# A change to a kernel

A Trainium2 kernel in raw Bass. Each change is traced through the code before it is run; then its result is given, and at the end why.

## The inputs

From the reference program:

~~~python
D_MODEL = 1024
BATCH = 1
SEQ = 2048
DEPTH = 1
DEC_BATCH = 8
DEC_SEQ = 4
PAST_LEN = 16384
PAGE_SIZE = 128
N_META = 16
D_MIX = D_MODEL
D_POOL = D_MIX // 2
D_REC = D_MIX - D_POOL
POOL_WINDOWS = (2, 4, 8, 16)
N_POOL_GROUPS = len(POOL_WINDOWS)
POOL_GROUP = D_POOL // N_POOL_GROUPS
POOL_BUF = max(POOL_WINDOWS) - 1
REC_HEAD_F = 128
N_REC_HEADS = D_REC // REC_HEAD_F
REC_HEAD_I = D_REC // N_REC_HEADS
REC_CHUNK = 64
D_FF = 2816
CONV_W = 3
D_IN = D_POOL + 4 * D_REC
EPS = 1e-6
kernel_name = 'hymba_pool_hgrn2_convffn_step'
_drawn_inputs = setup_inputs
def setup_inputs(seed: int = 0) -> dict:
    key = jax.random.key(seed)
    ks = jax.random.split(key, 21)
    nrm = lambda k, shape, s: jax.random.normal(k, shape, jnp.float32) * s
    return {
        'x_prompt': nrm(ks[0], (BATCH, SEQ, D_MODEL), 1.0),
        'x_sample': nrm(ks[1], (DEC_BATCH, DEC_SEQ, D_MODEL), 1.0),
        'state_pool': nrm(ks[2], (DEPTH, DEC_BATCH, POOL_BUF, D_POOL), 1.0),
        'state_rec': nrm(ks[3], (DEPTH, DEC_BATCH, N_REC_HEADS, REC_HEAD_F, REC_HEAD_I), 0.3),
        'state_conv': nrm(ks[4], (DEPTH, DEC_BATCH, CONV_W - 1, D_FF), 1.0),
        'meta_tokens': nrm(ks[5], (N_META, D_MODEL), 1.0),
        'norm1_g': 1.0 + nrm(ks[6], (DEPTH, D_MODEL), 0.02),
        'w_in': nrm(ks[7], (DEPTH, D_MODEL, D_IN), D_MODEL ** -0.5),
        'w_pool': nrm(ks[8], (DEPTH, N_POOL_GROUPS, POOL_GROUP, POOL_GROUP), POOL_GROUP ** -0.5),
        'pool_scale': 1.0 + nrm(ks[9], (DEPTH, D_POOL), 0.02),
        'lb_raw': nrm(ks[10], (DEPTH, D_REC), 0.1),
        'rec_norm_g': 1.0 + nrm(ks[11], (DEPTH, REC_HEAD_I), 0.02),
        'w_out': nrm(ks[12], (DEPTH, D_MIX, D_MODEL), D_MIX ** -0.5),
        'norm2_g': 1.0 + nrm(ks[13], (DEPTH, D_MODEL), 0.02),
        'w_a': nrm(ks[14], (DEPTH, D_MODEL, D_FF), D_MODEL ** -0.5),
        'w_b': nrm(ks[15], (DEPTH, D_MODEL, D_FF), D_MODEL ** -0.5),
        'conv_w': nrm(ks[16], (DEPTH, CONV_W, D_FF), CONV_W ** -0.5),
        'conv_b': nrm(ks[17], (DEPTH, D_FF), 0.01),
        'w_down': nrm(ks[18], (DEPTH, D_FF, D_MODEL), D_FF ** -0.5),
        'final_g': 1.0 + nrm(ks[19], (D_MODEL,), 0.02),
    }
def setup_inputs(seed=0):
    import zlib
    import numpy as np
    out = dict(_drawn_inputs(seed))
    spreads = {}
    factors = {'meta_tokens': 4.452,
     'pool_scale': 5.268,
     'rec_norm_g': 6.982,
     'norm2_g': 2.751,
     'conv_b': 8.0,
     'final_g': 2.843}
    for name, (base, spread) in spreads.items():
        noise = np.random.default_rng([zlib.crc32(name.encode()), seed]).standard_normal(out[name].shape)
        drawn = base * np.exp(spread * noise) if base else spread * noise
        out[name] = __import__('jax').numpy.asarray(drawn.astype(out[name].dtype))
    for name, factor in factors.items():
        out[name] = (out[name] * factor).astype(out[name].dtype)
    return out
~~~

## The kernel

This version passes the check below. Parts that the changes do not touch are left out, as marked.

~~~python
from contextlib import ExitStack, contextmanager
import numpy as np
import concourse.bass as bass
from concourse import mybir
F32 = mybir.dt.float32
F32R = mybir.dt.float32r
ALU = mybir.AluOpType
ACT = mybir.ActivationFunctionType
P = 128
D_MODEL = 1024
SEQ = 2048
DEC_BATCH = 8
DEC_SEQ = 4
N_META = 16
D_POOL = 512
POOL_BUF = 15
HEADS = 4
D_FF = 2816
EPS = 1e-6
Q_SCALE = float(P) ** -0.5
WINDOWS = (2, 4, 8, 16)
SAMPLES = DEC_BATCH * DEC_SEQ
HEAD = N_META + SAMPLES
SEQS = 1 + DEC_BATCH
# ... lines 25 to 27 left out
WIDE = HEAD + BLOCK
# ... lines 29 to 34 left out
HEAD_LEVELS = 4
EXT = POOL_BUF + N_META
# ... lines 37 to 49 left out
C_SEQ = C_HMASK + (1 + HEAD_LEVELS) * HEAD
C_COUNT = C_SEQ + SEQS
C_TWICE = C_COUNT + len(WINDOWS) * N_META
C_END = C_TWICE + HEAD
V_CONV_W, V_CONV_B, V_N1, V_N2, V_LB, V_SCALE, V_GN, V_END = 0, 66, 88, 96, 104, 108, 112, 113
def shape_tables():
# ... lines 56 to 60 left out
    t[:, C_MASK:C_MASK + P] = np.eye(P) * Q_SCALE
    for n in range(LEVELS):
        t[:, C_MASK + (n + 1) * P:C_MASK + (n + 2) * P] = level(2 ** n) * Q_SCALE
    reset = np.ones(WIDE, np.float32)
    reset[0] = 0
    reset[N_META:HEAD:DEC_SEQ] = 0
    reset[HEAD::P] = 0
    t[:, C_RESET:C_RESET + WIDE] = reset
    t[:HEAD, C_HMASK:C_HMASK + HEAD] = np.eye(HEAD) * Q_SCALE
    for n in range(HEAD_LEVELS):
        m = level(2 ** n)[:HEAD, :HEAD] * Q_SCALE
        if 2 ** n >= DEC_SEQ:
            m[:, N_META:] = 0
        t[:HEAD, C_HMASK + (n + 1) * HEAD:C_HMASK + (n + 2) * HEAD] = m
    t[:N_META, C_SEQ] = 1
    for n in range(DEC_BATCH):
        t[N_META + n * DEC_SEQ:N_META + (n + 1) * DEC_SEQ, C_SEQ + 1 + n] = 1
    for g, w in enumerate(WINDOWS):
        t[:, C_COUNT + g * N_META:C_COUNT + (g + 1) * N_META] = 1.0 / np.minimum(np.arange(N_META) + 1, w)
# ... lines 80 to 82 left out
class Order:
    def __init__(self, engine, sem):
        self.engine, self.sem, self.base, self.n = engine, sem, 0, 0
    def mark(self, instruction):
        instruction.then_inc(self.sem, 1)
        self.n += 1
    def settle(self):
        self.engine.wait_ge(self.sem, self.base + self.n)
# ... lines 91 to 98 left out
def trunk_step(nc, x_prompt, x_sample, state_pool, state_rec, state_conv, meta_tokens, vectors, w_in, w_pool,
               w_out, w_a, w_b, w_down, final_g, tables,
               y_prompt, y_sample, pool_prompt, rec_prompt, conv_prompt, pool_sample, rec_sample, conv_sample):
    with ExitStack() as ctx:
        def sb(name, shape, dt=F32):
            return ctx.enter_context(nc.sbuf_tensor(name, shape, dt))
        def sem(name):
            return ctx.enter_context(nc.semaphore(name))
# ... lines 107 to 137 left out
        arena = sb("arena", [P, 24956])
        ps = ctx.enter_context(nc.psum_tensor("ps", [P, 8, 512], F32))
# ... lines 140 to 143 left out
        hmasks = tab[0:HEAD, C_HMASK:C_HMASK + (1 + HEAD_LEVELS) * HEAD]
        gain = [vec[:, V_N1:V_N1 + KD], vec[:, V_N2:V_N2 + KD]]
        def part(at, *shape):
            n = int(np.prod(shape))
            v = arena[:, at:at + n]
            if len(shape) == 2:
                return v.rearrange("p (a b) -> p a b", a=shape[0])
            if len(shape) == 3:
                return v.rearrange("p (a b c) -> p a b c", a=shape[0], b=shape[1])
            return v
# ... lines 154 to 158 left out
        q_t = part(0, HEADS, WIDE)
        k_t = part(2240, HEADS, WIDE)
        g_t = part(4480, HEADS, WIDE)
        o_tok = part(6720, TILES + 1, 512)
        gate_t = g_t
        v_tok = part(9280, TILES + 1, 512)
        f_u = part(11840, 2, WIDE)
        f_low = part(12960, 2, WIDE)
        f_r = part(14080, 2, WIDE)
        f_one = part(19008, 2, WIDE)
        f_lb = part(20128, 2, WIDE)
        m_lv = [part(11840, LEVELS, BLOCK), part(15424, LEVELS, BLOCK)]
        dec = part(19008, 2, BLOCK)
        yg = part(11840, TILES, 512)
        hyg = part(13888, HEADS * HEAD)
        u_sum = part(23902, 2, POOL_BUF + BLOCK)
        a_all = part(20062, (1 + LEVELS) * P)
        a_sum = part(21086, 4 * P)
        kd_tok = part(21598, 2, P)
        kd = part(21854, 2, BLOCK)
        qe = part(22878, 2, BLOCK)
        hu_ext = part(15424, SEQS, EXT)
        hu_sum = part(15703, 2, SEQS * EXT)
# ... lines 182 to 195 stand in the diff
        conv = part(13348, 2, BLOCK)
        gelu = part(14372, 2, BLOCK)
        ha_ext = part(15396, 2, SEQS * (2 + N_META))
        hconv = part(15720, 2, SEQS * N_META)
        conv_rows = part(16008, D_FF)
        conv_in = part(18824, FT, 2 * DEC_BATCH)
        conv_out = part(19176, FT, 2 * DEC_BATCH)
        last_rows = part(0, D_POOL)
        ab_rows = part(20062, 2, 2 * P)
        w_loaded = [sem(f"w_loaded{s}") for s in range(4)]
        split_stored = [sem(f"split_stored{s}") for s in range(4)]
# ... lines 207 to 213 stand in the diff
        dve_order, act_order = sem("dve_order"), sem("act_order")
        setup_t, vec_ready, lb_exp, setup_done = sem("setup_t"), sem("vec_ready"), sem("lb_exp"), sem("setup_done")
        squared, hsquared, var_ready, guess_ready = sem("squared"), sem("hsquared"), sem("var_ready"), sem("guess_ready")
        xn_ready, hxn_ready, xt_done, hxt_done = sem("xn_ready"), sem("hxn_ready"), sem("xt_done"), sem("hxt_done")
        t32_ready, ht32_ready, h_hi_ready, hh_hi_ready = (
            sem("t32_ready"), sem("ht32_ready"), sem("h_hi_ready"), sem("hh_hi_ready"))
        h_ready, hh_ready = sem("h_ready"), sem("hh_ready")
        f_taken, f_exp, f_ln, g_ready = sem("f_taken"), sem("f_exp"), sem("f_ln"), sem("g_ready")
        q_taken, u_taken, v_taken = sem("q_taken"), sem("u_taken"), sem("v_taken")
        gate_taken, gate_ready, yg_ready, hyg_ready = sem("gate_taken"), sem("gate_ready"), sem("yg_ready"), sem("hyg_ready")
        pooled_ready, pool_done, pool_hi, pool_taken = (
            sem("pooled_ready"), sem("pool_done"), sem("pool_hi"), sem("pool_taken"))
        pool_in_t, pool_in_taken, u_rows_t, u_rows_ready = (
            sem("pool_in_t"), sem("pool_in_taken"), sem("u_rows_t"), sem("u_rows_ready"))
        dec_ready, dec_exp, kd_ready, eg_ready, qe_ready, lv_ready = (
            sem("dec_ready"), sem("dec_exp"), sem("kd_ready"), sem("eg_ready"), sem("qe_ready"), sem("lv_ready"))
# ... lines 230 to 233 left out
        hdec_ready, hdec_exp, hops_ready, ha_done, hat_ready = (
            sem("hdec_ready"), sem("hdec_exp"), sem("hops_ready"), sem("ha_done"), sem("hat_ready"))
        hkdt_done, hkdt_ready, hof_done, hof_ready, ho_done, ho_squared, ho_taken = (
            sem("hkdt_done"), sem("hkdt_ready"), sem("hof_done"), sem("hof_ready"), sem("ho_done"),
            sem("ho_squared"), sem("ho_taken"))
        v_seq_ready, hs_done, hs_ready, rec_stored = (
            sem("v_seq_ready"), sem("hs_done"), sem("hs_ready"), sem("rec_stored"))
# ... lines 241 to 273 left out
        def exponents(engine, out, g, half, size):
            o = out[:, 0:size].rearrange("p (n t) -> p n t", t=2 * half)
            gg = g[:, 0:size].rearrange("p (n t) -> p n t", t=2 * half)
            bb = gg[:, :, half - 1:half].broadcast_to([P, size // (2 * half), half])
            engine.tensor_tensor(o[:, :, 0:half], bb, gg[:, :, 0:half], ALU.subtract)
            return engine.tensor_tensor(o[:, :, half:2 * half], gg[:, :, half:2 * half], bb, ALU.subtract)
        def exponent(engine, b, h, i):
            g = g_t[:, h, HEAD:WIDE]
            if i == 1:
                if not (isinstance(b, int) and h == 0):
                    engine.wait_ge(kd_ready, 4 * b + h)
            elif not (isinstance(b, int) and h == 0 and i == 0):
                engine.wait_ge(lv_ready, LEVELS * (4 * b + h) + max(i - 1, 0))
            if i == LEVELS:
                gw = g.rearrange("p (w t) -> p w t", t=P)
                engine.tensor_tensor(dec[:, i % 2, :].rearrange("p (w t) -> p w t", t=P),
                                gw[:, :, P - 1:P].broadcast_to([P, TILES, P]), gw, ALU.subtract).then_inc(dec_ready, 1)
            else:
                exponents(engine, dec[:, i % 2, :], g, 2 ** i, BLOCK).then_inc(dec_ready, 1)
        @block.sync
        def _(sp):
# ... lines 295 to 320 left out
            def body(b):
# ... lines 322 to 346 left out
                for n in range(2):
                    cols = slice(n * 512, (n + 1) * 512)
                    for j in range(2):
# ... lines 350 to 352 left out
                        if (n, j) == (0, 0):
# ... lines 354 to 358 left out
                            sp.dma_start(fg, final_g.rearrange("(a d) -> a d", a=1).broadcast_to([P, D_MODEL])
# ... lines 360 to 371 left out
            sp.dma_start(x_tok[0:N_META, TILES, :], meta_tokens).then_inc(hx_loaded, 16)
            sp.dma_start(x_tok[N_META:HEAD, TILES, :], x_sample).then_inc(hx_loaded, 16)
            sp.dma_start(pool_rows[0:DEC_BATCH * POOL_BUF, :], state_pool.rearrange("n t c -> (n t) c")).then_inc(
                pool_state_loaded, 16)
            sp.dma_start(wp[:, :, :], w_pool.rearrange("g c d -> c g d")).then_inc(small_loaded, 16)
            sp.dma_start(pool_sample[:, 0:POOL_BUF - DEC_SEQ, :], state_pool[:, DEC_SEQ:POOL_BUF, :]).then_inc(stored, 16)
# ... lines 378 to 394 left out
        def _(pool):
            def units(j):
                for s in range(4):
# ... lines 398 to 401 left out
                    nc.gpsimd.tensor_tensor(w_lo[:, s, :], w_raw[:, s, 0, :], w_hi[:, s, :].bitcast(F32),
                                            ALU.subtract).then_inc(w_ready, 1)
# ... lines 404 to 415 left out
        def _(pe):
# ... lines 417 to 554 left out
            def attention(b, hd):
                def scores(i):
                    h, w, n = i // TILES, i % TILES, 16 * b + i
                    if i == 0:
                        pe.wait_ge(g_ready, 4 * b + HEADS)
# ... lines 560 to 566 left out
                    for l in range(1 + LEVELS):
                        out = ps[:, 2 * (i % 2) + l // 4, win(l % 4)]
                        if l == 0:
                            last = nc.tensor.matmul(out, k_t[:, h, c], q_t[:, h, c], start=True, stop=True)
# ... lines 571 to 574 left out
                def kd_transposed(i):
                    h, w, n = i // TILES, i % TILES, 16 * b + i
                    if w == 0:
                        pe.wait_ge(kd_ready, 4 * b + h + 1)
# ... lines 579 to 644 left out
            def head_attention():
                for h in range(HEADS):
                    hc = win(h)
                    pe.wait_ge(hops_ready, h + 1)
                    if h:
                        pe.wait_ge(hat_ready, h)
                        pe.wait_ge(hkdt_ready, h)
                    else:
                        pe.wait_ge(v_taken, 4)
                    for l in range(1 + HEAD_LEVELS):
                        out = ps[0:HEAD, 0, l * HEAD:(l + 1) * HEAD]
                        if l == 0:
                            last = nc.tensor.matmul(out, k_t[:, h, 0:HEAD], q_t[:, h, 0:HEAD], start=True, stop=True)
                        else:
                            last = nc.tensor.matmul(out, h_lv[:, l - 1, :], h_lv[:, l - 1, :], start=True, stop=True)
                    last.then_inc(ha_done, 1)
                    nc.tensor.transpose(ps[0:HEAD, 5, 0:P], h_kd, ident).then_inc(hkdt_done, 1)
                    if h:
# ... lines 663 to 674 stand in the diff
                    last = nc.tensor.matmul(ps[:, 4, 0:N_META], v_tok[0:HEAD, TILES, hc], ha_t[0:HEAD, 0:N_META],
                                            start=True, stop=True)
                    last.then_inc(hof_done, 1)
                    pe.wait_ge(hkdt_ready, h + 1)
                    pe.wait_ge(v_seq_ready, h + 1)
                    if h:
                        pe.wait_ge(hs_ready, h)
                    for n0 in range(0, SEQS, 4):
                        m = min(4, SEQS - n0)
                        last = nc.tensor.matmul(ps[:, 1 + n0 // 4, 0:m * P], kd_tok[0:HEAD, 0, :],
                                                v_seq[n0 // 4][0:HEAD, :, :], start=True, stop=True)
                    last.then_inc(hs_done, 1)
                    pe.wait_ge(hof_ready, h + 1)
                    nc.tensor.transpose(ps[0:HEAD, 4, 0:P], o_feat, ident).then_inc(ho_done, 1)
            def body(b, hd):
                if not hd:
                    pe.wait_ge(h_ready, 2 * (8 * b + TILES))
                    pe.wait_ge(x2_ready, 8 * b)
                for i in range(8):
                    if hd:
                        if i in (2, 3, 4, 5):
                            pe.wait_ge(f_taken, i - 1)
                        if i in (6, 7):
                            pe.wait_ge(q_taken, i - 5)
# ... lines 699 to 701 left out
                if hd:
                    pe.wait_ge(q_taken, 3)
                token_tiles(b, U_V, (4, 5, 6, 7), 2, hd)
                pe.wait_ge(q_taken, 4 * b + 4)
                if hd:
                    pe.wait_ge(pool_state_loaded, 16)
# ... lines 708 to 715 left out
                    pe.wait_ge(hs_ready, HEADS)
# ... lines 717 to 749 left out
            def up(b, hd):
                if hd:
                    pe.wait_ge(conv_state_loaded, 16)
# ... lines 753 to 886 left out
        def _(act):
# ... lines 888 to 896 left out
            def root_guess(v, out, ready, value, signal):
                act.wait_ge(ready, value)
                own.mark(nc.scalar.activation(out, v, ACT.Ln))
                own.settle()
                nc.scalar.activation(out, out, ACT.Exp, scale=-0.5).then_inc(signal, 1)
            def rows_hi(n, t):
                for half in range(2):
                    act.wait_ge(t32_ready, 2 * (n + t) + half + 1)
                    nc.scalar.copy(h_hi[:, 4 * half:4 * half + 4, main(t)],
                                   t32[:, half, :].rearrange("p (k n) -> p k n", k=4)).then_inc(h_hi_ready, 1)
            def head_hi(w):
                act.wait_ge(ht32_ready, w + 1)
                nc.scalar.copy((h_hi, h_pair)[w][:, :, 0:HEAD], t32[:, 0, 0:KD * HEAD].rearrange("p (k n) -> p k n", k=KD)
                               ).then_inc(hh_hi_ready, 1)
            def decays(b, h, steps):
                for i in steps:
                    act.wait_ge(dec_ready, 8 * (4 * b + h) + i + 1)
                    nc.scalar.activation(dec[:, i % 2, :], dec[:, i % 2, :], ACT.Exp).then_inc(dec_exp, 1)
                    if i == LEVELS:
                        g = g_t[:, h, HEAD:WIDE]
                        if not (isinstance(b, int) and h == 0):
                            act.wait_ge(s_ready, 16 * b if h < 2 else 16 * b + 4 * (h - 1))
# ... lines 919 to 934 stand in the diff
                    nc.scalar.copy(o_tok[0:HEAD, TILES, win(h)], ps[0:HEAD, 4, 0:P]).then_inc(ho_taken, 1)
                    act.wait_ge(ho_taken, h + 1)
                    if h:
# ... lines 938 to 945 stand in the diff
                for h in range(HEADS):
                    u, r, l1, l2 = (t[:, h % 2, lo:WIDE] for t in (f_u, f_r, f_one, f_lb))
                    act.wait_ge(f_taken, 4 * b + h + 1)
                    if h >= 2:
                        act.wait_ge(g_ready, 4 * b + h - 1)
                    own.mark(nc.scalar.activation(u, u, ACT.Exp, scale=-1.0))
                    own.settle()
                    own.mark(nc.scalar.activation(l1, u, ACT.Ln, bias=one))
                    nc.scalar.activation(l2, u, ACT.Ln, scale=lb[:, 0, h:h + 1], bias=one).then_inc(f_ln, 1)
                    own.settle()
                    nc.scalar.activation(r, l1, ACT.Exp, scale=-1.0).then_inc(f_exp, 1)
                for h in range(HEADS):
                    act.wait_ge(unit_done, UNITS * b + U_Q + h + 1)
                    if hd:
                        nc.scalar.activation(q_t[:, h, 0:HEAD], ps[:, 2 + h % 2, 0:HEAD], ACT.Silu)
                    nc.scalar.activation(q_t[:, h, HEAD:WIDE], ps[:, fq_bank(h, hd), :], ACT.Silu).then_inc(q_taken, 1)
# ... lines 962 to 967 stand in the diff
                for t in range(TILES):
                    nc.scalar.copy(v_tok[:, t, :], ps[:, 4 + t, :]).then_inc(v_taken, 1)
                def take_gate(g):
                    act.wait_ge(unit_done, UNITS * b + U_GATE + g + 1)
                    act.wait_ge(eg_ready, 4 * b + g + 1)
                    if hd:
                        at = win(2 + g % 2).start
                        nc.scalar.copy(gate_t[:, g, 0:HEAD], ps[:, 4, at:at + HEAD])
                    nc.scalar.copy(gate_t[:, g, HEAD:WIDE], ps[:, 6 + g % 2, :]).then_inc(gate_taken, 1)
                def silu(g):
                    act.wait_ge(gate_taken, 4 * b + g + 1)
                    nc.scalar.activation(gate_t[:, g, lo:WIDE], gate_t[:, g, lo:WIDE], ACT.Silu).then_inc(gate_ready, 1)
                def take_u(g):
                    act.wait_ge(unit_done, UNITS * b + U_U + g + 1)
                    if g:
                        act.wait_ge(pooled_ready, 4 * b + g)
                    if hd:
                        he = hu_ext
                        nc.scalar.copy(he[:, 0, POOL_BUF:EXT], ps[:, 7, 0:N_META])
                        nc.scalar.copy(he[:, 1:SEQS, POOL_BUF:POOL_BUF + DEC_SEQ],
                                       ps[:, 7, N_META:HEAD].rearrange("p (n t) -> p n t", t=DEC_SEQ))
                        nc.scalar.copy(u_rows[:, g * SAMPLES:(g + 1) * SAMPLES], ps[:, 7, N_META:HEAD])
# ... lines 990 to 1007 left out
                if hd:
# ... lines 1009 to 1011 left out
                    act.dma_start(pool_sample[:, POOL_BUF - DEC_SEQ:POOL_BUF, :], pool_rows[0:SAMPLES, :]).then_inc(
                        u_rows_ready, 16)
                    act.wait_ge(rec_stored, 16 * HEADS)
# ... lines 1015 to 1087 left out
                if hd:
                    act.dma_start(conv_rows[0:16, :], state_conv.rearrange("n r f -> (n r) f")).then_inc(
                        conv_state_loaded, 16)
# ... lines 1091 to 1104 left out
                def head_tile(m, r):
# ... lines 1106 to 1113 left out
                    nc.scalar.copy(hae[:, 0, 2:2 + N_META], ps[:, 6 + r, 0:N_META])
                    own.mark(nc.scalar.copy(hae[:, 1:SEQS, 2:2 + DEC_SEQ],
                                            ps[:, 6 + r, N_META:HEAD].rearrange("p (n t) -> p n t", t=DEC_SEQ)))
                    own.settle()
                    nc.scalar.activation(hcv, hae[:, :, 2:2 + N_META], ACT.Identity, bias=bias, scale=w2).then_inc(
# ... lines 1119 to 1204 left out
                if hd:
                    act.wait_ge(hout_ready, 1)
                    act.dma_start(y_sample, x_tok[N_META:HEAD, TILES, :]).then_inc(hout_ready, 16)
            act.wait_ge(vec_ready, 1)
            nc.scalar.preload_act_table_set("natural_log_exp_and_others")
            nc.scalar.activation(lb[:, 0, :], lb[:, 0, :], ACT.Exp).then_inc(lb_exp, 1)
# ... lines 1211 to 1232 left out
            act.wait_ge(rec_stored, 16 * HEADS)
        @block.vector
        def _(dve):
            own = Order(dve, dve_order)
            v = nc.vector
            def root(x, y, t, mean, ready, guess, gvalue, src):
                own.settle()
                v.tensor_scalar(x, src, mean, EPS, ALU.mult, ALU.add).then_inc(ready, 1)
                root_step(x, y, t, guess, gvalue)
            def root_step(x, y, t, guess, gvalue):
                dve.wait_ge(guess, gvalue)
                own.mark(v.tensor_tensor(t, y, y, ALU.mult))
                own.settle()
                own.mark(v.tensor_tensor(t, t, x, ALU.mult))
                own.settle()
                own.mark(v.tensor_scalar(t, t, -0.5, 1.5, ALU.mult, ALU.add))
                own.settle()
                own.mark(v.tensor_tensor(y, y, t, ALU.mult))
                own.settle()
# ... lines 1252 to 1255 left out
            def rows(n, w, x, t, bank0, ahead=True):
                banks = bank0 if isinstance(bank0, tuple) else (bank0, bank0 + 1)
                for half in range(2):
# ... lines 1259 to 1261 left out
                    v.tensor_tensor(t32[:, half, :].rearrange("p (k n) -> p k n", k=4),
                                    ps[:, banks[half], :].rearrange("p (k n) -> p k n", k=4),
                                    gain[w][:, 4 * half:4 * half + 4].unsqueeze(2).broadcast_to([P, 4, P]),
# ... lines 1265 to 1267 left out
                for half in range(2):
                    dve.wait_ge(h_hi_ready, 2 * (n + t) + half + 1)
                    v.tensor_tensor(h_lo[:, 4 * half:4 * half + 4, main(t)],
                                    t32[:, half, :].rearrange("p (k n) -> p k n", k=4),
                                    h_hi[:, 4 * half:4 * half + 4, main(t)].bitcast(F32),
                                    ALU.subtract).then_inc(h_ready, 1)
            def head_rows(w):
# ... lines 1275 to 1280 left out
                v.tensor_tensor(th, ps[:, 4, 0:KD * HEAD].rearrange("p (k n) -> p k n", k=KD),
                                gain[w].unsqueeze(2).broadcast_to([P, KD, HEAD]), ALU.mult).then_inc(ht32_ready, 1)
# ... lines 1283 to 1285 left out
                v.tensor_tensor(lo, th, hi.bitcast(F32), ALU.subtract).then_inc(hh_ready, 1)
# ... lines 1287 to 1351 left out
            def forget_gates(b, hd):
# ... lines 1353 to 1363 left out
                def cumulate(h):
                    dve.wait_ge(f_ln, 4 * b + h + 1)
                    low = f_low[:, h % 2, c]
                    own.mark(v.scalar_tensor_tensor(out=low, in0=low, scalar=lb[:, 2, h:h + 1], in1=f_one[:, h % 2, c],
                                                    op0=ALU.mult, op1=ALU.subtract))
                    own.settle()
                    own.mark(v.tensor_tensor(low, low, f_lb[:, h % 2, c], ALU.add))
                    own.settle()
                    v.tensor_tensor_scan(g_t[:, h, c], reset[:, c], low, 0.0, ALU.mult, ALU.add).then_inc(g_ready, 1)
                def keys(h):
                    dve.wait_ge(f_exp, 4 * b + h + 1)
                    u, r, step = f_u[:, h % 2, c], f_r[:, h % 2, c], f_one[:, h % 2, c]
                    own.mark(v.scalar_tensor_tensor(out=step, in0=u, scalar=1.0, in1=r, op0=ALU.add, op1=ALU.mult))
                    own.settle()
                    own.mark(v.scalar_tensor_tensor(out=r, in0=step, scalar=-2.0, in1=r, op0=ALU.add, op1=ALU.mult))
                    own.settle()
                    own.mark(v.scalar_tensor_tensor(out=k_t[:, h, c], in0=u, scalar=f_rest[:, h:h + 1], in1=r,
# ... lines 1381 to 1383 left out
                for h in range(HEADS):
                    cumulate(h)
                    keys(h)
                    if h + 2 < HEADS:
                        own.settle()
                        dve.wait_ge(g_ready, 4 * b + h + 1)
                        clamp(h + 2)
                own.settle()
            def window_sums(src, bufs, size, g, dims):
                now, shift = src, 1
                for i in range(g + 1):
                    nxt = bufs[i % 2]
                    if i:
                        own.settle()
                    start = 2 * shift - 1
                    own.mark(v.tensor_tensor(dims(nxt, start, size), dims(now, start, size),
                                             dims(now, start - shift, size - shift), ALU.add))
                    now, shift = nxt, 2 * shift
                own.settle()
                return now
            def pool_low(b, hd, g):
                dve.wait_ge(pool_hi, 4 * b + g + 1)
                sc = vec[:, V_SCALE + g:V_SCALE + g + 1]
                if hd:
                    at = win(2 + g % 2).start
                    v.scalar_tensor_tensor(out=h_lo[:, g, 0:HEAD], in0=ps[:, 4, at:at + HEAD], scalar=sc,
                                           in1=h_hi[:, g, 0:HEAD].bitcast(F32), op0=ALU.mult, op1=ALU.subtract)
                v.scalar_tensor_tensor(out=h_lo[:, g, HEAD:WIDE], in0=ps[:, 6 + g % 2, :], scalar=sc,
                                       in1=h_hi[:, g, HEAD:WIDE].bitcast(F32), op0=ALU.mult,
                                       op1=ALU.subtract).then_inc(pool_taken, 1)
            def pool_group(b, hd, g):
                w = WINDOWS[g]
                if hd:
                    dve.wait_ge(pool_in_taken, 1)
                    if g:
                        own.settle()
                        dve.wait_ge(pooled_ready, g)
                    own.mark(v.tensor_copy(
                        hu_ext[:, 1:SEQS, 0:POOL_BUF],
                        pool_in[:, g * 120:(g + 1) * 120].rearrange("p (n t) -> p n t", t=POOL_BUF)))
                    own.settle()
                dve.wait_ge(u_taken, 4 * b + g + 1)
                if hd:
                    own.mark(v.tensor_copy(u_hist[:, g, :], hu_ext[:, 0, EXT - POOL_BUF:EXT]))
                    own.settle()
# ... lines 1429 to 1433 left out
                    own.mark(v.tensor_tensor(s[:, 0, POOL_BUF:EXT], s[:, 0, POOL_BUF:EXT],
                                             tab[:, C_COUNT + g * N_META:C_COUNT + (g + 1) * N_META], ALU.mult))
                    own.settle()
                    v.tensor_tensor(pooled[:, g, 0:N_META], s[:, 0, POOL_BUF:EXT], hu_ext[:, 0, POOL_BUF:EXT],
                                    ALU.subtract)
                    v.scalar_tensor_tensor(
                        out=pooled[:, g, N_META:HEAD].rearrange("p (n t) -> p n t", t=DEC_SEQ),
                        in0=s[:, 1:SEQS, POOL_BUF:POOL_BUF + DEC_SEQ], scalar=1.0 / w,
                        in1=hu_ext[:, 1:SEQS, POOL_BUF:POOL_BUF + DEC_SEQ], op0=ALU.mult, op1=ALU.subtract)
                ue = u_ext(hd)
                own.mark(v.tensor_copy(ue[:, 0:POOL_BUF], u_hist[:, g, :]))
                own.settle()
                own.mark(v.tensor_copy(u_hist[:, g, :], ue[:, BLOCK:BLOCK + POOL_BUF]))
                s = window_sums(ue, (u_sum[:, 0, :], u_sum[:, 1, :]), POOL_BUF + BLOCK, g, lambda t, a, z: t[:, a:z])
                v.scalar_tensor_tensor(out=pooled[:, g, HEAD:WIDE], in0=s[:, POOL_BUF:POOL_BUF + BLOCK],
                                       scalar=1.0 / w, in1=ue[:, POOL_BUF:POOL_BUF + BLOCK], op0=ALU.mult,
                                       op1=ALU.subtract).then_inc(pooled_ready, 1)
            def pool_states():
                dve.wait_ge(pool_in_t, 1)
                dve.wait_ge(g_ready, 4)
                own.mark(v.memset(hu_ext, 0.0))
# ... lines 1455 to 1491 stand in the diff
                            v_seq[n0 // 4][0:HEAD, :, :],
                            v_tok[0:HEAD, TILES, win(h)].unsqueeze(1).broadcast_to([HEAD, m, P]),
                            tab[0:HEAD, C_SEQ + n0:C_SEQ + n0 + m].unsqueeze(2).broadcast_to([HEAD, m, P]), ALU.mult)
                    last.then_inc(v_seq_ready, 1)
                    dve.wait_ge(ha_done, h + 1)
                    own.mark(v.tensor_tensor(ha_all[0:HEAD, :], ps[0:HEAD, 0, 0:(1 + HEAD_LEVELS) * HEAD], hmasks,
                                             ALU.mult))
# ... lines 1499 to 1511 stand in the diff
            def level_operand(out, e, k, q, half, size):
                def halves(t):
                    t = t[:, 0:size].rearrange("p (n t) -> p n t", t=2 * half)
                    return t[:, :, 0:half], t[:, :, half:2 * half]
                (ol, orr), (el, er) = halves(out), halves(e)
                v.tensor_tensor(ol, halves(k)[0], el, ALU.mult)
                return v.tensor_tensor(orr, halves(q)[1], er, ALU.mult)
            def operand(b, h, i):
                q, k = q_t[:, h, HEAD:WIDE], k_t[:, h, HEAD:WIDE]
                n = 16 * b + (0 if h < 2 else 4 * (h - 1))
                if i in (0, LEVELS) and not (isinstance(n, int) and n == 0):
                    dve.wait_ge(su_done if i else a_done, n)
                dve.wait_ge(dec_exp, 8 * (4 * b + h) + i + 1)
                if i < LEVELS:
                    level_operand(m_lv[h % 2][:, i, :], dec[:, i % 2, :], k, q, 2 ** i, BLOCK).then_inc(lv_ready, 1)
                    return
                v.tensor_tensor(kd[:, h % 2, :], k, dec[:, i % 2, :], ALU.mult).then_inc(kd_ready, 1)
                dve.wait_ge(eg_ready, 4 * b + h + 1)
                v.scalar_tensor_tensor(out=qe[:, h % 2, :], in0=q, scalar=Q_SCALE, in1=qe[:, h % 2, :], op0=ALU.mult,
                                       op1=ALU.mult).then_inc(qe_ready, 1)
            def operands(b, h):
                dve.wait_ge(q_taken, 4 * b + 4)
# ... lines 1534 to 1568 left out
            def mixer_output(b, hd):
# ... lines 1570 to 1589 left out
                for t in range(TILES):
# ... lines 1591 to 1593 left out
                    v.tensor_tensor(h_lo[:, 4:8, main(t)], yg[:, t, :].rearrange("p (k n) -> p k n", k=4),
                                    h_hi[:, 4:8, main(t)].bitcast(F32), ALU.subtract).then_inc(y_taken, 1)
                if hd:
# ... lines 1597 to 1601 left out
                    v.tensor_tensor(h_lo[:, 4:8, 0:HEAD], hy, h_hi[:, 4:8, 0:HEAD].bitcast(F32), ALU.subtract).then_inc(
# ... lines 1603 to 1614 left out
            def up(b, hd):
                if hd:
                    own.mark(v.memset(ha_ext[:, :, :], 0.0))
                    dve.wait_ge(conv_in_t, 1)
                    own.mark(v.tensor_copy(conv_in[:, :, :], ps[:, 6, 0:FT * 16].rearrange("p (f n) -> p f n", f=FT)))
                    own.settle()
                def tile(j, r, first):
# ... lines 1622 to 1625 left out
                    if hd:
# ... lines 1627 to 1633 left out
                        own.mark(v.tensor_copy(conv_hist[:, bass.ds(ft, 1), :], hae[:, 0:1, N_META:N_META + 2]))
                        v.tensor_copy(conv_out[:, bass.ds(ft, 1), :].rearrange("p a (n r) -> p (a n) r", r=2),
                                      hae[:, 1:SEQS, DEC_SEQ:DEC_SEQ + 2])
                        own.mark(v.scalar_tensor_tensor(out=hcv, in0=hae[:, :, 1:1 + N_META], scalar=w1, in1=hcv,
                                                        op0=ALU.mult, op1=ALU.add))
                        own.settle()
                        v.scalar_tensor_tensor(out=hcv, in0=hae[:, :, 0:N_META], scalar=w0, in1=hcv,
                                               op0=ALU.mult, op1=ALU.add).then_inc(hconv_ready, 1)
                    ae, cv = a_ext[:, r, :], conv[:, r, :]
                    own.mark(v.tensor_copy(ae[:, 0:2], conv_hist[:, bass.ds(ft, 1), :].rearrange("p a b -> p (a b)")))
                    own.settle()
                    dve.wait_ge(a_taken, n + 1)
                    own.mark(v.scalar_tensor_tensor(out=cv, in0=ae[:, 1:1 + BLOCK], scalar=w1, in1=cv, op0=ALU.mult,
                                                    op1=ALU.add))
                    own.settle()
# ... lines 1649 to 1652 left out
                    if hd:
                        dve.wait_ge(up_b_done, n + 1)
                        dve.wait_ge(hgelu_ready, n + 1)
                        v.tensor_tensor(acts[:, bass.ds(ft, 1), 0:N_META], hcv[:, 0:1, :],
                                        ps[:, 6 + r:7 + r, 64:64 + N_META], ALU.mult)
                        v.tensor_tensor(
                            acts[:, bass.ds(ft, 1), N_META:HEAD].rearrange("p a (n t) -> p (a n) t", t=DEC_SEQ),
                            hcv[:, 1:SEQS, 0:DEC_SEQ],
                            ps[:, 6 + r, 64 + N_META:64 + HEAD].rearrange("p (n t) -> p n t", t=DEC_SEQ),
# ... lines 1662 to 1672 left out
            def down(b, hd):
                lo = 0 if hd else HEAD
                first = 8 * b + 8
                def pair(n, i):
                    for kk in range(2):
                        dve.wait_ge(act_hi_ready, 2 * FT * b + FT * n + 2 * i + kk + 1)
                        v.tensor_tensor(act_lo[:, kk, lo:WIDE],
                                        acts[:, bass.ds(2 * i + kk, 1), lo:WIDE].rearrange("p a b -> p (a b)"),
                                        act_hi[:, kk, lo:WIDE].bitcast(F32), ALU.subtract).then_inc(act_lo_ready, 1)
# ... lines 1682 to 1684 left out
                own.settle()
# ... lines 1686 to 1701 left out
                dve.wait_ge(squared, 12 * b + 16)
                if hd:
                    dve.wait_ge(hsquared, 3)
                root(var[:, :], rstd[:, :], rtmp[:, :], 1.0 / D_MODEL, var_ready, guess_ready, 2 * b + 3,
                     sumsq[:, :])
                dve.wait_ge(fg_loaded, 16 * (b + 1))
                for t in range(TILES):
                    v.scalar_tensor_tensor(out=x_tok[:, t, :], in0=x_tok[:, t, :], scalar=rstd[:, t:t + 1],
                                           in1=fg, op0=ALU.mult, op1=ALU.mult).then_inc(out_ready, 1)
                if hd:
                    x = x_tok[0:HEAD, TILES, :]
                    v.scalar_tensor_tensor(out=x, in0=x, scalar=rstd[0:HEAD, TILES:TILES + 1], in1=fg[0:HEAD, :],
                                           op0=ALU.mult, op1=ALU.mult).then_inc(hout_ready, 1)
            def body(b, hd):
                forget_gates(b, hd)
                dve.wait_ge(g_ready, 4 * b + HEADS)
# ... lines 1718 to 1726 stand in the diff
                if hd:
                    residual_and_norm(b, hd)
                else:
                    residual_by_token(b)
                up(b, hd)
                down(b, hd)
                final_norm(b, hd)
            own.mark(v.memset(sumsq[:, :], 1.0))
            own.mark(v.memset(osumsq[:, :, :], 1.0))
            dve.wait_ge(setup_t, 1)
            own.mark(v.tensor_copy(vec[:, :], ps[:, 0, 0:V_END]))
            own.settle()
            raw = vec[:, V_LB:V_LB + HEADS]
            own.mark(v.tensor_copy(lb[:, 3, :], raw))
            own.settle()
            v.tensor_tensor(lb[:, 0, :], raw, lb[:, 3, :], ALU.subtract).then_inc(vec_ready, 1)
            dve.wait_ge(lb_exp, 1)
            own.mark(v.reciprocal(lb[:, 1, :], lb[:, 0, :]))
            own.settle()
            own.mark(v.tensor_tensor(lb[:, 3, :], lb[:, 0, :], lb[:, 1, :], ALU.mult))
            own.settle()
            own.mark(v.tensor_tensor(lb[:, 0, :], lb[:, 3, :], lb[:, 3, :], ALU.subtract))
            own.settle()
            own.mark(v.tensor_scalar(lb[:, 1, :], lb[:, 0, :], -1.0, 1.0, ALU.mult, ALU.add))
            own.mark(v.tensor_scalar(lb[:, 2, :], lb[:, 0, :], 0.0, None, ALU.is_le))
            own.settle()
# ... lines 1753 to 1759 left out
def kernel(x_prompt, x_sample, state_pool, state_rec, state_conv, meta_tokens, norm1_g, w_in, w_pool, pool_scale,
# ... lines 1761 to 1763 left out
    given = {
        "x_prompt": x_prompt[0], "x_sample": np.reshape(x_sample, (SAMPLES, D_MODEL)), "state_pool": state_pool[0],
        "state_rec": state_rec[0], "state_conv": state_conv[0], "meta_tokens": meta_tokens,
# ... lines 1767 to 1771 left out
    outs = {
        "y_prompt": (SEQ, D_MODEL), "y_sample": (SAMPLES, D_MODEL), "pool_prompt": (POOL_BUF, D_POOL),
        "rec_prompt": (HEADS, P, P), "conv_prompt": (2, D_FF), "pool_sample": (DEC_BATCH, POOL_BUF, D_POOL),
        "rec_sample": (DEC_BATCH, HEADS, P, P), "conv_sample": (DEC_BATCH, 2, D_FF),
# ... lines 1776 to 1783 left out
    return (y[None], np.reshape(ys, (DEC_BATCH, DEC_SEQ, D_MODEL)), pp[None, None], rp[None, None], cp[None, None],
            pool_s[None], rs[None], cs[None])
~~~

## The check

Each version is built for the chip and then run in the instruction-level simulator with its race detector on. The run must end, and the outputs must be finite and agree with the reference within bounds. A version can fail by a data race, a semaphore race, a deadlock, NaN or inf, wrong values, a read of memory that it has not written, or a refusal by the build. The simulator fills memory that was never written with NaN and refuses most reads of bytes that still belong to an earlier tile. The race detector takes semaphore waits and drains, with what follows from them, as order. Queue order serves between TensorE's matmuls and transposes, except in the row-tile case below; on another engine it does not order a compute instruction's write after an earlier compute instruction's read, whatever the distance. It also counts as data races, when nothing orders them, two engines on one PSUM bank and 32-partition quadrant, reads included; two matmuls from different row tiles of one tiling mode into one bank and quadrant; and two Pool instructions in which different Q7 cores both read or both write the same 16 partitions, the cores being counted from each operand's start partition. A wait on an engine's compute instruction covers its earlier compute instructions. Most reads of SBUF or PSUM bytes last written under another tensor's name are refused, padding included.

## Change 1, to the kernel above

~~~diff
--- before.py
+++ after.py
@@ -182,14 +182,14 @@
         pool_rows = part(16261, 512)
         u_rows = part(16773, HEADS * SAMPLES)
         pool_in = part(16901, HEADS * DEC_BATCH * POOL_BUF)
-        s0 = part(17392, DEC_BATCH, P)
+        s0 = [part(17392, DEC_BATCH, P), part(19008, DEC_BATCH, P)]
         h_lv = part(18416, HEAD_LEVELS, HEAD)
-        h_dec = part(18608, 2 + HEAD_LEVELS, HEAD)
+        h_dec = [part(18608, 2 + HEAD_LEVELS, HEAD), part(20600, 2 + HEAD_LEVELS, HEAD)]
         ha_t = part(18896, HEAD)
         o_feat = part(18944, HEAD)
         ha_all = part(21086, (1 + HEAD_LEVELS) * HEAD)
         h_kd = part(21326, HEAD)
-        h_qe = part(21374, HEAD)
+        h_qe = [part(21374, HEAD), part(20888, HEAD)]
         v_seq = [part(22366, 4, P), part(23390, 4, P), part(21422, 1, P)]
         acts = part(0, FT, WIDE)
         a_ext = part(12320, 2, 2 + BLOCK)
@@ -207,7 +207,7 @@
         w_hi_ready, w_ready, unit_done = sem("w_hi_ready"), sem("w_ready"), sem("unit_done")
         tab_loaded, vec_loaded, small_loaded = sem("tab_loaded"), sem("vec_loaded"), sem("small_loaded")
         pool_state_loaded, conv_state_loaded, rec_state_loaded = (
-            sem("pool_state_loaded"), sem("conv_state_loaded"), sem("rec_state_loaded"))
+            sem("pool_state_loaded"), sem("conv_state_loaded"), [sem(f"rec_state_loaded{i}") for i in range(2)])
         x_loaded = [sem(f"x_loaded{t}") for t in range(TILES)]
         x_next_loaded = [sem(f"x_next_loaded{t}") for t in range(TILES)]
         hx_loaded, fg_loaded = sem("hx_loaded"), sem("fg_loaded")
@@ -663,12 +663,12 @@
                         pe.wait_ge(u_taken, h)
                     feature_tile(0, U_U + h, h, 6, 7, 1)
                     pe.wait_ge(hat_ready, h + 1)
-                    pe.wait_ge(rec_state_loaded, 16 * (h + 1))
+                    pe.wait_ge(rec_state_loaded[h % 2], 16 * (h // 2 + 1))
                     if h:
                         pe.wait_ge(ho_taken, h)
                     for n in range(DEC_BATCH):
                         c = N_META + n * DEC_SEQ
-                        nc.tensor.matmul(ps[:, 4, c:c + DEC_SEQ], s0[:, n, :], h_qe[:, c:c + DEC_SEQ], start=n == 0,
+                        nc.tensor.matmul(ps[:, 4, c:c + DEC_SEQ], s0[h % 2][:, n, :], h_qe[h % 2][:, c:c + DEC_SEQ], start=n == 0,
                                          stop=False, skip_group_check=True)
                     nc.tensor.matmul(ps[:, 4, N_META:HEAD], v_tok[0:HEAD, TILES, hc], ha_t[0:HEAD, N_META:HEAD],
                                      start=False, stop=True, skip_group_check=True)
@@ -919,16 +919,29 @@
                         nc.scalar.activation(g_end[:, h, :], g.rearrange("p (w t) -> p w t", t=P)[:, :, P - 1],
                                              ACT.Exp)
                         nc.scalar.activation(qe[:, h % 2, :], g, ACT.Exp).then_inc(eg_ready, 1)
+            def head_decays(h):
+                act.wait_ge(hdec_ready, h + 1)
+                nc.scalar.activation(h_dec[h % 2], h_dec[h % 2], ACT.Exp).then_inc(hdec_exp, 1)
+            def head_states(h):
+                if h >= 2:
+                    act.wait_ge(rec_stored, 16 * (h - 1))
+                act.dma_start(s0[h % 2], state_rec[:, h].rearrange("n d v -> d n v")).then_inc(rec_state_loaded[h % 2], 16)
+            def head_states_out(h):
+                act.wait_ge(hs_ready, h + 1)
+                act.dma_start(rec_sample[:, h].rearrange("n d v -> d n v"), s0[h % 2]).then_inc(rec_stored, 16)
             def head_recurrence(take_u):
                 for h in range(HEADS):
-                    act.wait_ge(hdec_ready, h + 1)
-                    nc.scalar.activation(h_dec[:, :, :], h_dec[:, :, :], ACT.Exp).then_inc(hdec_exp, 1)
+                    act.wait_ge(hkdt_done, h + 1)
                     if h:
-                        act.wait_ge(rec_stored, 16 * h)
-                    act.dma_start(s0, state_rec[:, h].rearrange("n d v -> d n v")).then_inc(rec_state_loaded, 16)
-                    act.wait_ge(hkdt_done, h + 1)
+                        act.wait_ge(hs_done, h)
                     nc.scalar.copy(kd_tok[0:HEAD, 0, :], ps[0:HEAD, 5, 0:P]).then_inc(hkdt_ready, 1)
+                    if h:
+                        head_states_out(h - 1)
+                    if h + 1 < HEADS:
+                        head_decays(h + 1)
                     take_u(h)
+                    if h + 1 < HEADS:
+                        head_states(h + 1)
                     act.wait_ge(hof_done, h + 1)
                     nc.scalar.copy(o_feat, ps[:, 4, 0:HEAD]).then_inc(hof_ready, 1)
                     act.wait_ge(ho_done, h + 1)
@@ -938,8 +951,7 @@
                         act.wait_ge(ho_squared, h)
                     nc.scalar.activation(o_junk[0:HEAD, :], o_tok[0:HEAD, TILES, win(h)], ACT.Square,
                                          accum_out=osumsq[0:HEAD, TILES, h:h + 1]).then_inc(ho_squared, 1)
-                    act.wait_ge(hs_ready, h + 1)
-                    act.dma_start(rec_sample[:, h].rearrange("n d v -> d n v"), s0).then_inc(rec_stored, 16)
+                head_states_out(HEADS - 1)
             def body(b, hd):
                 lo = 0 if hd else HEAD
                 one = tab[:, C_RESET + 1:C_RESET + 2]
@@ -962,6 +974,10 @@
                 nc.scalar.preload_act_table_set("natural_log_exp_and_others")
                 for h in range(1 if hd else 2):
                     decays(b, h, range(1 + LEVELS))
+                if hd:
+                    act.wait_ge(kd_ready, 1)
+                    head_states(0)
+                    head_decays(0)
                 act.wait_ge(unit_done, UNITS * b + U_V + 4)
                 if hd:
                     nc.scalar.copy(v_tok[0:HEAD, TILES, :], ps[0:HEAD, 2, :])
@@ -1455,37 +1471,47 @@
                 own.mark(v.memset(hu_sum[:, :, :], 0.0))
                 own.settle()
                 v.tensor_copy(pool_in, ps[:, 6, 0:480]).then_inc(pool_in_taken, 1)
+            def head_clear():
+                own.mark(v.memset(h_lv[:, :, :], 0.0))
+                for d in h_dec:
+                    own.mark(v.memset(d[:, :, :], 0.0))
+                own.settle()
+            def head_exponents(h):
+                g = g_t[:, h, 0:HEAD]
+                gs = g[:, N_META:HEAD].rearrange("p (n t) -> p n t", t=DEC_SEQ)
+                d = h_dec[h % 2]
+                if h >= 2:
+                    dve.wait_ge(hs_ready, h - 1)
+                v.tensor_tensor(d[:, 0, 0:N_META], g[:, N_META - 1:N_META].broadcast_to([P, N_META]),
+                                g[:, 0:N_META], ALU.subtract)
+                v.tensor_tensor(d[:, 0, N_META:HEAD].rearrange("p (n t) -> p n t", t=DEC_SEQ),
+                                gs[:, :, DEC_SEQ - 1:DEC_SEQ].broadcast_to([P, DEC_BATCH, DEC_SEQ]), gs,
+                                ALU.subtract)
+                last = v.tensor_copy(d[:, 1, :], g)
+                for l in range(HEAD_LEVELS):
+                    last = exponents(v, d[:, 2 + l, :], g, 2 ** l, HEAD if 2 ** l < DEC_SEQ else N_META)
+                last.then_inc(hdec_ready, 1)
+            def head_operands(h):
+                q, k = q_t[:, h, 0:HEAD], k_t[:, h, 0:HEAD]
+                d = h_dec[h % 2]
+                dve.wait_ge(hdec_exp, h + 1)
+                if h:
+                    dve.wait_ge(ha_done, h)
+                    dve.wait_ge(hkdt_done, h)
+                if h >= 2:
+                    dve.wait_ge(hof_done, h - 1)
+                v.tensor_tensor(h_kd, k, d[:, 0, :], ALU.mult)
+                v.scalar_tensor_tensor(out=h_qe[h % 2], in0=q, scalar=Q_SCALE, in1=d[:, 1, :], op0=ALU.mult,
+                                       op1=ALU.mult)
+                for l in range(HEAD_LEVELS):
+                    last = level_operand(h_lv[:, l, :], d[:, 2 + l, :], k, q, 2 ** l,
+                                         HEAD if 2 ** l < DEC_SEQ else N_META)
+                last.then_inc(hops_ready, 1)
             def head_attention():
                 dve.wait_ge(v_taken, 4)
-                dve.wait_ge(q_taken, 4)
-                dve.wait_ge(g_ready, 4)
-                own.mark(v.memset(h_lv[:, :, :], 0.0))
-                own.mark(v.memset(h_dec[:, :, :], 0.0))
-                own.settle()
                 for h in range(HEADS):
-                    g = g_t[:, h, 0:HEAD]
-                    gs = g[:, N_META:HEAD].rearrange("p (n t) -> p n t", t=DEC_SEQ)
-                    q, k = q_t[:, h, 0:HEAD], k_t[:, h, 0:HEAD]
                     if h:
                         dve.wait_ge(hs_done, h)
-                        dve.wait_ge(hs_ready, h)
-                    v.tensor_tensor(h_dec[:, 0, 0:N_META], g[:, N_META - 1:N_META].broadcast_to([P, N_META]),
-                                    g[:, 0:N_META], ALU.subtract)
-                    v.tensor_tensor(h_dec[:, 0, N_META:HEAD].rearrange("p (n t) -> p n t", t=DEC_SEQ),
-                                    gs[:, :, DEC_SEQ - 1:DEC_SEQ].broadcast_to([P, DEC_BATCH, DEC_SEQ]), gs,
-                                    ALU.subtract)
-                    last = v.tensor_copy(h_dec[:, 1, :], g)
-                    for l in range(HEAD_LEVELS):
-                        last = exponents(v, h_dec[:, 2 + l, :], g, 2 ** l, HEAD if 2 ** l < DEC_SEQ else N_META)
-                    last.then_inc(hdec_ready, 1)
-                    dve.wait_ge(hdec_exp, h + 1)
-                    v.tensor_tensor(h_kd, k, h_dec[:, 0, :], ALU.mult)
-                    v.scalar_tensor_tensor(out=h_qe, in0=q, scalar=Q_SCALE, in1=h_dec[:, 1, :], op0=ALU.mult,
-                                           op1=ALU.mult)
-                    for l in range(HEAD_LEVELS):
-                        last = level_operand(h_lv[:, l, :], h_dec[:, 2 + l, :], k, q, 2 ** l,
-                                             HEAD if 2 ** l < DEC_SEQ else N_META)
-                    last.then_inc(hops_ready, 1)
                     for n0 in range(0, SEQS, 4):
                         m = min(4, SEQS - n0)
                         last = v.tensor_tensor(
@@ -1499,13 +1525,18 @@
                     own.settle()
                     v.tensor_reduce(ha_t[0:HEAD, :], ha_all[0:HEAD, :].rearrange("p (l t) -> p t l", t=HEAD),
                                     mybir.AxisListType.X, ALU.add).then_inc(hat_ready, 1)
+                    if h + 1 < HEADS:
+                        head_exponents(h + 1)
                     pool_group(0, 1, h)
+                    if h + 1 < HEADS:
+                        head_operands(h + 1)
                     dve.wait_ge(hs_done, h + 1)
                     v.tensor_copy(state[:, h, :], ps[:, 1, 0:P])
                     for n in range(DEC_BATCH):
                         c = N_META + n * DEC_SEQ + DEC_SEQ - 1
                         i = n + 1
-                        last = v.scalar_tensor_tensor(out=s0[:, n, :], in0=s0[:, n, :], scalar=h_dec[:, 1, c:c + 1],
+                        last = v.scalar_tensor_tensor(out=s0[h % 2][:, n, :], in0=s0[h % 2][:, n, :],
+                                                      scalar=h_dec[h % 2][:, 1, c:c + 1],
                                                       in1=ps[:, 1 + i // 4, (i % 4) * P:(i % 4 + 1) * P], op0=ALU.mult,
                                                       op1=ALU.add)
                     last.then_inc(hs_ready, 1)
@@ -1718,9 +1749,12 @@
                 for h in range(1 if hd else 2):
                     operands(b, h)
                 if hd:
+                    head_clear()
+                    head_exponents(0)
+                    head_operands(0)
                     pool_states()
                     head_attention()
-                    dve.wait_ge(hs_ready, HEADS)
+                    dve.wait_ge(rec_stored, 16 * HEADS)
                     operands(b, 1)
                 attention(b, hd)
                 mixer_output(b, hd)
~~~

### Trace

**Step 1. The hunks.**
- Tiles: `s0` gets a second slot at 19008, `h_dec` one at 20600, `h_qe` one at 20888.
- Semaphores: `rec_state_loaded` becomes a list of two.
- PE: waits `rec_state_loaded[h % 2]` at `16 * (h // 2 + 1)` and reads the slotted operands.
- ACT: state loads, decays and stores become functions. Stores run one head late; decays and loads run one head early. `hs_done` now guards `kd_tok`. Head 0's load and decay move before the `U_V` wait, behind `kd_ready` 1.
- DVE: clear, exponents and operands become functions, one head ahead. Waits on `q_taken`, `g_ready` and per-head `hs_ready` leave.
- DVE body: head 0's preparation precedes `pool_states`; the wait before `operands(b, 1)` becomes `rec_stored` 64.

**Step 2. New bytes.** WIDE is 48+512=560. `s0[1]` covers 19008 to 20032, exactly `dec`, inside `f_one` (19008 to 20128). `h_dec[1]` has 6*48=288 words, 20600 to 20888; `h_qe[1]` ends at 20936. Both lie in `f_lb` (20128 to 21248) and in `a_all` (20062 to 21086). `ha_all` starts at 21086. `s0[0]` ends at 18416, where `h_lv` begins, and starts after `pool_in` ends at 17381. No two head tiles overlap. The arena does not grow.

**Step 3. Does the early clear hit live forget-gate data?** `head_clear` writes `h_dec[1]` over `f_lb`. ACT's writes finished before `f_ln`, on which `cumulate` waits. DVE's reads are marked and `forget_gates` ends in `own.settle()`. The clear itself is settled before `head_exponents(0)`, and slot 1 is also initialized before head 1. Columns 16 to 47 of levels 2 and 3 stay finite through at most two Exps and feed no operand.

**Step 4. Does the load of `s0[1]` collide with `dec` of head 0?** The load is issued by ACT in its h=0 trip. Earlier ACT passed `act.wait_ge(kd_ready, 1)`, whose increment sits on DVE's read of `dec[:, 1]`; the seven `lv_ready` reads are earlier on DVE and covered. ACT's own Exps precede them through `dec_exp`. Head 0 is finished with `dec`.

**Step 5. Can head 1's exponents enter `dec` during the head phase?** `exponent(…, 1, 0)` needs only `lv_ready` 7, and i=1 only `kd_ready` 1, both already met. On another engine these would race the DMA. The caller lies in left-out lines (404 to 415, 1534 to 1568). The printed body has `dve.wait_ge(g_ready, 4 * b + HEADS)` directly before the operands; `operand` does not read g, whereas `exponent` does. Head 0's exponent also has no wait for `keys(3)`, which only DVE's settle gives. That fits DVE issuing it in `operands`. In that case `dve.wait_ge(rec_stored, 16 * HEADS)` precedes the writes of `dec` and `m_lv[1]`. No printed line shows a collision; this remains the principal uncertainty.

**Step 6. Removed waits for head 0.** `head_operands(0)` reads q and k; `head_exponents(0)` reads g. `operands(b, 0)` waits `q_taken` 4, whose last increment follows ACT's copies of the head columns. The body waits `g_ready` 4, and `k_t` is marked and settled. `hdec_exp` 1 orders the Exp result.

**Step 7. Slot reuse on DVE and PE.** h=1: `head_operands(1)` waits `ha_done` 1 and `hkdt_done` 1, so PE has read `h_lv` and `h_kd`; `h_qe[1]` is fresh. h=2: it adds `hof_done` 1, so head 0's reads of `h_qe[0]` are over. `head_exponents(2)`, in trip 1, waits `hs_ready` 1, after trip 0's scalar reads of `h_dec[0]`. h=3 does the same with `hof_done` 2 and `hs_ready` 2, for slot 1.

**Step 8. Does losing `hs_ready` expose `ha_all`?** Trip h overwrites `ha_all` after trip h-1's reduce read it, and DVE queue order would not serve. But `hs_done` h comes from PE after PE waited `hat_ready` h, which is on that reduce. The same `hs_done` wait covers PE's reads of `ha_t` and `v_seq`. The PSUM result banks 1 to 3 are still released to PE by `hs_ready`.

**Step 9. ACT and DMA counts.** `kd_tok` is rewritten at h=1 after `hs_done` 1, past PE's read. Loads: slot 0 reaches 16 and 32 for h=0 and 2; slot 1 the same for h=1 and 3; PE waits 16, 16, 32, 32. Load 2 is issued in trip 1 after `rec_stored` 16, when only store 0 has been issued. Load 3, in trip 2, waits 32 with stores 0 and 1 issued. Stores 2 and 3 can be in flight together on one semaphore, but the only later threshold is the full 64. The Trainium skill's DMA page warns of intermediate counts with shared semaphores; none is used while a later store is outstanding. DVE's update of `s0` follows `hs_done`, behind PE's load wait, and its store follows `hs_ready`.

**Step 10. Is there a cycle?** ACT's `head_decays(0)` needs `hdec_ready` 1, given after `operands(0, 0)`; that needs only decays already issued by ACT. Trip 0: ACT waits `hdec_ready` 2 before `take_u(0)`; DVE issues `head_exponents(1)` before `pool_group(0)`, which wants `take_u(0)`. Good direction. `head_operands(1)` wants `hdec_exp` 2, already issued by ACT, and PE's first two results. Trip 1: ACT stores head 0 on `hs_ready` 1, DVE's trip 0 end, before decay 2; DVE needs that decay only after its trip 1 pool group. Load 2 waits only on a DMA. Trip 3 skips lookahead. Then `head_states_out(3)` waits `hs_ready` 4, and DVE waits for the stores without ACT needing anything later from it.

**Step 11. Later overlap.** Main attention rewrites `a_all` over `h_dec[1]` and `h_qe[1]`. By `rec_stored` 64 DVE's scalar reads, ACT's Exp and PE's head-3 matmuls have all completed through `hs_ready` and `hs_done`. `u_ext(hd)` has no printed address, so nothing can be concluded from it.

**Step 12. Operands.** Shapes match the old single-slot forms, and scalars are [P,1]. New DVE reads pair SBUF operands at partition 0. No new PSUM access appears; bank 5 is reused only after `hkdt_ready`.

**Step 13. Weighing.** The printed lines order every new reuse. The riskiest access is the DMA use of `s0[1]` over `dec`, closed before by `kd_ready` 1 and after by DVE's `rec_stored` 64, provided the hidden caller of `exponent` is DVE at that place. The forecast is a pass, with a data race as the main alternative.

Verdict before the run: it passes the check (chance of passing: 75 in 100).

### Result

The version passed the check. It also gave the right result on a Trainium2 chip.

## Why change 1 passed

A near version failed with a data race:

~~~text
RaceCondition: Single-core race (core 0)
WRITE(arena) without proper synchronization with prior op READ(arena) that updates rec_stored to 64, but this WRITE only waited on rec_stored >= 32. The prior op is SDMA packets on HWDGE queue of Activation (qActDynamicHW) engines 0,1,2,3,4,5,6,7,8,9,10,11,12,13,14,15 (#7 on engine 0).
Prior Instruction I-7044 : ACT DMACopy wait:S[hs_ready]>=4 out=[dt.float32@out_rec_sample_set+49152:[[128, 128], [65536, 8], [1, 128]]] in=[dt.float32@arena_set+19008:[[24956, 128], [128, 8], [1, 128]]] queue=qActDynamicHW mode=Copy oob_is_err=True cce_op=AluOpType.bypass single_packet=False ant_dge_precooked=True  update:S[rec_stored]+=16
[cut]
~~~

From that version to this one:

~~~diff
--- before.py
+++ after.py
@@ -1755,5 +1755,5 @@
                     pool_states()
                     head_attention()
-                    dve.wait_ge(hs_ready, HEADS)
+                    dve.wait_ge(rec_stored, 16 * HEADS)
                     operands(b, 1)
                 attention(b, hd)
~~~

The easiest place to break it is the second `s0` slot, `part(19008, DEC_BATCH, P)`. It is exactly `dec`. `head_states_out(HEADS - 1)` reads it by DMA once `hs_ready` is 4. In the near version `operands(b, 1)` waited only for `hs_ready` 4, so it could start beside that store.

The message names the read: I-7044, `wait:S[hs_ready]>=4`, source `arena_set+19008`, raising `rec_stored` to 64. The write had seen only 32, the count that load 3 requires. The message is cut before the writer; likely it is head 1's exponent into `dec`. `dve.wait_ge(rec_stored, 16 * HEADS)` orders all four stores before it.

The rule: `hs_ready` says that the states are computed, not that the DMA has read them. The DMA's own full completion count says that. The message shows this, and the Trainium skill's DMA page makes the full count the completion signal.

Before the change the single `s0` at 17392 to 18416 missed `dec` and lay in `m_lv[1]`. Those writes wait for `dec_exp`, and ACT has `act.wait_ge(rec_stored, 16 * HEADS)` in its body, likely ahead of head 1's decays, whose call is left out.

The race detector's report is the near version's only run shown; no chip run of it is given. The passing version was right on the chip.

The trace in hindsight. The forecast was right. Steps 5 and 13 decided it: they pick out `s0[1]` over `dec` and name the `rec_stored` 64 wait as the line that closes it. Step 9's counts hold on recount: loads wait for 16 and 32, and the final wait is for 64. Step 5 rested on a guess that DVE issues `exponent` inside `operands`, because the caller is left out. The near version's race and its cure by one DVE wait support that the endangered write follows that wait, but the cut message does not name its engine. Step 11 left the address of `u_ext(hd)` open; the pass shows no race there.

To carry over. When a buffer stored by DMA is moved onto scratch that is rewritten later, check that the first rewrite follows the store's own full completion count, not merely the semaphore that released the store.
